# A change to a kernel

A Trainium2 kernel in raw Bass. Each change is traced through the code before it is run; then its result is given, and at the end why.

## The inputs

From the reference program:

~~~python
D_MODEL = 1024
BATCH = 1
SEQ = 256
DEPTH = 2
NORM_EPS = 1e-6
D_FF = 256 * ((8 * D_MODEL // 3 + 255) // 256)
CHUNK = 64
MIX_W = D_MODEL
M_DH = 64
M_W = MIX_W // 4
M_HEADS = M_W // M_DH
R_DH = 64
R_W = MIX_W // 4
R_HEADS = R_W // R_DH
ROPE_BASE = 10000.0
G_DH = 128
G_W = MIX_W - M_W - R_W
G_HEADS = G_W // G_DH
CONV_K = 4
IN_SIZES = (M_W, M_W, M_W, M_W, M_HEADS, M_HEADS,
            R_W, R_W, R_W, R_W,
            G_W, G_W, G_W, G_W, G_HEADS, G_HEADS)
IN_W = sum(IN_SIZES)
D_MIX = D_MODEL
GLA_HEADS = 4
GLA_WIDTH = D_MIX // 2
GLA_DV = GLA_WIDTH // GLA_HEADS
GLA_DK = GLA_DV // 2
GLA_GATE_RANK = 16
GLA_GATE_NORMALIZER = 16.0
SGU_WIDTH = D_MIX - GLA_WIDTH
SGU_GROUPS = 4
SGU_GROUP_DIM = SGU_WIDTH // SGU_GROUPS
SGU_WINDOW = 128
COL_Q = GLA_HEADS * GLA_DK
COL_K = GLA_HEADS * GLA_DK
COL_V = GLA_WIDTH
COL_R = GLA_WIDTH
COL_A = GLA_GATE_RANK
COL_SU = SGU_WIDTH
COL_SV = SGU_WIDTH
PEER_HEADS = 8
PEER_NKEYS = 128
PEER_TOPK = 16
PEER_DQ = 256
def setup_inputs(seed=0):
    out = dict(first_inputs(seed))
    for name, value in second_inputs(seed + 1).items():
        if name != "x":
            out[name + "_2"] = value
    return out
def setup_inputs(seed=0):
    import zlib
    import numpy as np
    out = dict(_drawn_inputs(seed))
    spreads = {}
    factors = {'m_i_bias': 64.0,
     'm_out_norm': 4.452,
     'r_out_norm': 4.469,
     'g_out_norm': 3.413,
     'ffn2_norm': 3.595,
     'b_gate_2': 4.482,
     'gla_norm_g_2': 7.229,
     'sgu_ln_g_2': 7.656,
     'sgu_ln_b_2': 18.335,
     'sgu_b_2': 17.37}
    for name, (base, spread) in spreads.items():
        noise = np.random.default_rng([zlib.crc32(name.encode()), seed]).standard_normal(out[name].shape)
        drawn = base * np.exp(spread * noise) if base else spread * noise
        out[name] = __import__('jax').numpy.asarray(drawn.astype(out[name].dtype))
    for name, factor in factors.items():
        out[name] = (out[name] * factor).astype(out[name].dtype)
    return out
~~~

## The kernel

This version passes the check below. Parts that the changes do not touch are left out, as marked.

~~~python
from contextlib import ExitStack
import numpy as np
import concourse.bass as bass
from concourse import mybir
F32 = mybir.dt.float32
U32 = mybir.dt.uint32
F32R = mybir.dt.float32r
F16 = mybir.dt.float16
ALU = mybir.AluOpType
ACT = mybir.ActivationFunctionType
AX_X = mybir.AxisListType.X
P = 128
D = 1024
T = 256
NB = T // P
DC = D // P
DEPTH = 2
D_FF = 2816
FT = D_FF // P
# ... lines 20 to 22 left out
NKEYS = 128
# ... lines 24 to 30 left out
LEVELS = 7
# ... lines 32 to 40 left out
C_ID, C_TRI, C_ONE, C_IOTA = 0, 128, 256, 384
C_N = C_IOTA + 128
C_RET, C_COS, C_SIN, C_N1 = 0, 1024, 1088, 1152
# ... lines 44 to 77 left out
    for part, stages in parts:
# ... lines 79 to 85 left out
def build_program(nc, x, stream, consts, consts1, levels, p1, p2, swt, wa, wgu, rows1, rows2, rows3, out):
    ctx = ExitStack()
    with ctx:
        def sem(name):
            return ctx.enter_context(nc.semaphore(name))
# ... lines 91 to 101 left out
        xcs = at("xsp", place, [P, DC, 2, T], F32R)
        xsp = xcs.rearrange("p c s t -> p s c t")
# ... lines 104 to 110 left out
        acts = at("acts", place + 8192 + 4 * 1536, [P, 4, P])
# ... lines 112 to 116 left out
        hsp = at("hsp", place, [P, 2, 2, T], F32R)
# ... lines 118 to 128 left out
        st = at("st", place, [P, 32])
# ... lines 130 to 138 left out
        ACC = [ctx.enter_context(nc.psum_tensor(f"acc{i}", [P, 512], F32)) for i in range(4)]
        ident = cst[:, C_ID:C_ID + 128]
# ... lines 141 to 158 left out
        masks = area(LEVELS, P)
        def lvl(n):
            return masks[:, n, :]
# ... lines 162 to 164 left out
        cst1 = area(C_N1)
# ... lines 166 to 169 left out
        tok = area(NB, 1792)
# ... lines 171 to 195 left out
        rope = area(NB, 512)
        ropt = area(4, 512)
# ... lines 198 to 203 left out
        NT = area(4, NB, P)
        XI = area(8, P)
# ... lines 206 to 219 left out
        TI = over(xs[:, 0:1, :], "p (a t) -> p a t", a=8, t=P)
        WI = over(xs[:, 1:2, :], "p (a t) -> p a t", a=8, t=P)
# ... lines 222 to 227 stand in the diff
        swt_sb = area(4, P)
        wa_sb = area(DC, 16)
# ... lines 230 to 254 left out
        job_done = sem("job_done")
        tok_taken = sem("tok_taken")
# ... lines 257 to 290 left out
        act_low = sem("act_low")
        xsp_high = sem("xsp_high")
        rows_free = sem("rows_free")
        side_free = sem("side_free")
        named = {}
        def ev(name):
            if name not in named:
                named[name] = sem(name)
            return named[name]
        def halves(a, n):
            if len(a.shape) == 3:
                a = a.rearrange("p m t -> p (m t)")
            return a.rearrange("p (k r s) -> p k r s", r=2, s=1 << n)
        class Group:
            def __init__(self, part, name):
                self.k, self.j, self.u = BASE[part, name]
            def bank(self, q):
                return W[(self.k + q) % 4]
            def claim(self, pe, q, it=0):
                n = (self.k + q) // 4
                if n > 0:
                    pe.wait_ge(bank_free[(self.k + q) % 4], n + it)
            def ready(self, eng, q):
                eng.wait_ge(job_done, self.j + q + 1)
            def ready_unit(self, eng, i, it=0):
                eng.wait_ge(unit_done, self.u + i + 1 + it)
            def free(self, ins, q):
                ins.then_inc(bank_free[(self.k + q) % 4], 1)
            def freed(self, eng, q, it=0):
                eng.wait_ge(bank_free[(self.k + q) % 4], (self.k + q) // 4 + 1 + it)
            def unit(self, pe, i, it=0):
                n = self.u + i
                pe.wait_ge(low_done, n + 1 + it)
                return wsp[:, n % SPLIT, :, :]
        class Pairs(Group):
            def bank(self, c):
                return W[(self.k + c // 2) % 4][:, T * (c % 2):T * (c % 2) + T]
            def both(self, c):
                return W[(self.k + c // 2) % 4][:, :]
            def free(self, ins, c, n=1):
                ins.then_inc(bank_free[(self.k + c // 2) % 4], n)
            def freed(self, eng, c):
                eng.wait_ge(bank_free[(self.k + c // 2) % 4], (self.k + c // 2) // 4 + 1 + c % 2)
# ... lines 334 to 342 left out
        class Splitter:
            def __init__(self, eng, high):
                self.eng, self.high, self.next = eng, high, 0
            def one(self, n, it=0, body=6):
                src, dst = ring[:, n % RING, :], wsp[:, n % SPLIT, :, :]
                if self.high:
# ... lines 349 to 351 left out
                    self.eng.activation(dst[:, 0, :], src, ACT.Copy).then_inc(high_done, 1)
# ... lines 353 to 356 left out
            def upto(self, n):
                while self.next <= min(n, UNITS - 1):
                    self.one(self.next)
                    self.next += 1
        TILES = 2 * DEPTH * FT
# ... lines 362 to 375 left out
        def _(sp):
# ... lines 377 to 395 left out
            def act_out(U, l, j, q, it=0):
# ... lines 397 to 400 left out
                else:
                    sp.dma_start(second_rows[l][j][:, P:T], acts[:, j % 4, :]).then_inc(acts_slot[j % 4], 16)
            def second_back(l, j, it=0):
                if j >= 4:
                    sp.wait_ge(gated, NKEYS * l + j - 3 + it * UNITS_BODY)
# ... lines 406 to 454 left out
        def serve(pool, a, times=1):
            for _ in range(times):
                served[0] += 1
                pool.wait_ge(ev("square_ready"), served[0])
                pool.tensor_tensor(a, a, mhalf.broadcast_to(a.shape), ALU.pow).then_inc(ev("rsqrt_ready"), 1)
        def pool_mix1(pool, step, part, l):
            serve(pool, st[:, 2:3])
            serve(pool, st[:, 3:4])
            pool.wait_ge(ev("mrow_ready"), l + 1)
            pool.dma_start(row_dram[l], mrow[0:4, :]).then_inc(rows_out, 16)
            serve(pool, kn)
# ... lines 466 to 482 stand in the diff
                    .then_inc(zeroed, 16)
            pool.wait_ge(ev("conv_silu"), 3 * l + 3)
# ... lines 485 to 487 left out
            for _ in range(2):
# ... lines 489 to 491 left out
        def _(pool):
# ... lines 493 to 499 left out
            for l in range(DEPTH):
                serve(pool, st[:, 2:3])
                serve(pool, st[:, 3:4])
                if l == 0:
                    pool.dma_start(masks, levels[LEVELS:2 * LEVELS].rearrange("n p t -> p n t")).then_inc(const_in, 16)
                    pool.dma_start(cst1, consts1).then_inc(const_in, 16)
                    pool.dma_start(pr2[:, :, :], p2.rearrange("l p n -> p l n")).then_inc(const_in, 16)
                    pool.wait_ge(const_in, 48)
                    load_rows(rows2[0, 0], rows2[0, 1])
# ... lines 509 to 514 stand in the diff
            serve(pool, st[:, 3:4])
# ... lines 516 to 523 stand in the diff
                pool.wait_ge(rows_free, 3 * l + 1)
                load_rows(rows3[l, 0], rows3[l, 1])
                pool.wait_ge(ev("bc_ready"), l + 1)
                for m in range(LEVELS + 1):
                    s = 1 << m
                    if m >= 2:
                        pool.wait_ge(ev("lv_exp"), (LEVELS + 1) * l + m - 1)
# ... lines 531 to 548 left out
                with pool.Fori(0, POOL_LOWS // RING) as it:
                    for n in range(first, first + RING):
                        pool.wait_ge(high_done, n + 1 + RING * it)
                        dst = wsp[:, n % SPLIT, :, :]
                        pool.tensor_tensor(dst[:, 1, :], ring[:, n % RING, :], dst[:, 0, :].bitcast(F32), ALU.subtract)                            .then_inc(low_done, 1)
# ... lines 554 to 563 left out
                pool.wait_ge(scattered, ROUND * PH * (l + 1))
                pool.wait_ge(g_done, GROUPS * (l + 1))
                pool.dma_start(h, saved).then_inc(h_back, 16)
# ... lines 567 to 572 stand in the diff
        def _(pe):
            PARTS = ((0, 0), (0, 1), (1, 0))
            def busy_bank(G, q, n):
                G.claim(pe, q)
                for _ in range(n):
                    pe.matmul(G.bank(q)[:, :], lhsT=xsp[:, 0, 6, 0:128],
# ... lines 579 to 598 left out
            def norm_xT(part, src, first, second, busy, between=None):
# ... lines 600 to 611 left out
                if between is not None:
                    acc_claim(pe, between)
                    for _ in range(5):
                        pe.matmul(ACC[0][:, :], lhsT=xsp[:, 0, 6, 0:128],
                                  rhs=xcs[:, 4, :, :].rearrange("p s t -> p (s t)"), start=True, stop=True)
                for c in range(DC):
                    if c == 0:
                        pe.wait_ge(ev(second[0]), second[1])
                    elif c == DC // 2:
# ... lines 621 to 626 stand in the diff
                busy_bank(G, 3, busy)
                for q in range(n):
# ... lines 629 to 634 left out
                    mm.then_inc(job_done, 1)
                return G
            def down_unit(G, i, act, first, last, it=0):
                w = G.unit(pe, i, it)
                for b in range(NB):
                    order = [(m, n) for n in range(2) for m in range(3)] if last else [(m, n) for m in range(3) for n in range(2)]
                    for m, n in order:
                        pa, pw = PARTS[m]
                        mm = pe.matmul(ACC[2 * b + n][:, :], lhsT=act[:, pa, 128 * b:128 * b + 128],
                                       rhs=w[:, pw, 512 * n:512 * n + 512],
                                       start=(first and m == 0), stop=(last and m == 2))
                        if last and m == 2 and n == 0:
                            mm.then_inc(ev("half_block"), 1)
# ... lines 648 to 657 stand in the diff
                            mm = pe.matmul(ACC[2 * b + n][:, :], lhsT=acts[u][:, pa, 128 * b:128 * b + 128],
                                           rhs=ws[u][:, pw, 512 * n:512 * n + 512], start=False, stop=(u == 1 and m == 2))
                            if u and m == 2 and n == 0:
                                mm.then_inc(ev("half_block"), 1)
                        if b:
                            mm.then_inc(unit_done, 1)
                        elif u:
                            mm.then_inc(ev("first_block"), 1)
            def ffn(part, n, tiles):
# ... lines 667 to 673 left out
                def down(t, first, last, it=0):
                    pe.wait_ge(act_low, tiles + t + 1 + 2 * it)
# ... lines 676 to 689 left out
            def mix1(part, l):
# ... lines 691 to 698 left out
                def tokens(t):
# ... lines 700 to 702 left out
                    elif i == 0 and g >= 2:
                        pe.wait_ge(tok_taken, 8 * l + 2 * (g - 1))
# ... lines 705 to 721 left out
                mm.then_inc(job_done, 1)
# ... lines 723 to 729 left out
                mm.then_inc(job_done, 1)
# ... lines 731 to 739 left out
                pe.matmul(o[:, 20:24], lhsT=ones, rhs=cg[:, 1, 4:8], start=True, stop=True).then_inc(job_done, 1)
# ... lines 741 to 746 left out
                mm.then_inc(job_done, 1)
                def head_sums(name, sq_):
# ... lines 749 to 754 left out
                    mm.then_inc(job_done, 1)
# ... lines 756 to 758 left out
                def spread(name, src, first, n):
                    G = Group(part, name)
                    for q in range(2):
# ... lines 762 to 767 left out
                        mm.then_inc(job_done, 1)
# ... lines 769 to 776 left out
                mm.then_inc(job_done, 1)
# ... lines 778 to 782 left out
                mm.then_inc(job_done, 1)
                def pair_products(name, first):
                    G = Group(part, name)
                    for q in range(2):
# ... lines 787 to 793 left out
                        mm.then_inc(job_done, 1)
# ... lines 795 to 800 left out
                bb, inv0 = Group(part, "bb"), Group(part, "inv0")
                n8 = NT.rearrange("p h b t -> p (h b) t")
                for half in range(2):
                    bb.freed(pe, half)
                    inv0.claim(pe, half)
                    for m in range(4):
                        mm = pe.transpose(inv0.bank(half)[:, 128 * m:128 * m + 128], n8[:, 4 * half + m, :], ident)
                    mm.then_inc(job_done, 1)
                tokens(0)
# ... lines 810 to 846 stand in the diff
                        i = 2 * n + q
                        G.claim(pe, q)
                        for b in range(NB):
                            t = slice(128 * b, 128 * b + 128)
                            pe.transpose(G.bank(q)[:, 128 * b:128 * b + 128], cT[:, 4 + i, t], ident)
                            mm = pe.transpose(G.bank(q)[:, 256 + 128 * b:384 + 128 * b], cT[:, 8 + i, t], ident)
                        mm.then_inc(job_done, 1)
                def head_scores(name, qk, q0, k0, pair):
# ... lines 855 to 857 left out
                    for b in range(NB):
                        for i in (2 * pair, 2 * pair + 1):
# ... lines 860 to 863 left out
                            else:
                                pe.matmul(G.bank(i)[:, 256:384], lhsT=kh[:, 128:256], rhs=qh[:, 128:256],
                                          start=True, stop=True).then_inc(job_done, 1)
                def head_out(name, p, v, n, of):
                    G, scores = Group(part, name), Group(part, of)
                    for b in range(NB):
# ... lines 870 to 877 left out
                        mm.then_inc(job_done, 1)
# ... lines 879 to 911 left out
                pe.wait_ge(ev("rope_ready"), l + 1)
                for q in range(4):
# ... lines 914 to 918 left out
                    mm.then_inc(job_done, 1)
                pe.wait_ge(tok_taken, 8 * l + 4)
# ... lines 921 to 932 left out
                def heads(name, pairs):
# ... lines 934 to 939 left out
                    mm.then_inc(job_done, 1)
# ... lines 941 to 946 left out
                pe.wait_ge(tok_taken, 8 * l + 6)
# ... lines 948 to 963 left out
                pe.wait_ge(tok_taken, 8 * (l + 1))
                G = Group(part, "wout0")
                for c in range(4):
                    Y0.freed(pe, c)
                    down_unit(G, c, xsp[:, :, c, :], c == 0, False)
                Y1 = make_xT(part, y, "yT1", ("y_ready", l + 1), 4, 4)
                G = Group(part, "wout1")
# ... lines 971 to 979 stand in the diff
                G.claim(pe, 0)
                pe.wait_ge(ev("wa_low"), l + 1)
                for c in range(DC):
                    X.freed(pe, c)
                    for m, (px, pw) in enumerate(PARTS):
                        mm = pe.matmul(G.bank(0)[0:16, 0:T], lhsT=w16[:, pw, 16 * c:16 * c + 16], rhs=xsp[:, px, c, :],
                                       start=(c == 0 and m == 0), stop=(c == DC - 1 and m == 2))
                mm.then_inc(job_done, 1)
                S, G, QK4 = G, Group(part, "logg"), Group(part, "tt")
                for q in range(4):
                    QK4.claim(pe, q)
                    product_unit(QK4, q, QK4.bank(q)[:, 0:T])
                    if q == 0:
# ... lines 993 to 998 left out
                        mm.then_inc(job_done, 1)
                K = Group(part, "tok")
                taken = 8 * (DEPTH + l)
                def tokens(t):
# ... lines 1003 to 1005 left out
                    elif i == 0 and g >= 2:
                        pe.wait_ge(tok_taken, taken + 2 * (g - 1))
# ... lines 1008 to 1016 left out
                def diagonal():
# ... lines 1018 to 1022 left out
                    for m in range(2):
                        for b in range(NB):
                            for odd in range(2):
# ... lines 1026 to 1029 left out
                                if m and b:
                                    mm.then_inc(job_done, 1)
                def level_products(n):
                    G = Group(part, f"lvl{n}")
                    pe.wait_ge(ev("lv_ready"), (LEVELS + 1) * l + n + 1)
                    G.claim(pe, 0)
                    G.claim(pe, 1)
                    for m in range(2):
                        for b in range(NB if n < LEVELS else 1):
                            for odd in range(2):
# ... lines 1040 to 1047 left out
                                if m and (b or n == LEVELS):
                                    mm.then_inc(job_done, 1)
# ... lines 1050 to 1058 left out
                pe.wait_ge(tok_taken, taken + 2)
                L.freed(pe, 0)
                L.freed(pe, 1)
                for b in range(NB):
# ... lines 1063 to 1069 left out
                    mm.then_inc(job_done, 1)
# ... lines 1071 to 1076 left out
                for b in range(NB):
# ... lines 1078 to 1081 left out
                    mm.then_inc(job_done, 1)
                pe.wait_ge(tok_taken, taken + 8)
                G = Group(part, "wout")
                for c in range(4):
                    Y0.freed(pe, c)
                    down_unit(G, c, ysp[:, :, c, :], c == 0, False)
                Y1 = make_xT(part, y, "yT1", ("y_ready", DEPTH + l + 1), 4, 4)
# ... lines 1089 to 1097 stand in the diff
                for q in range(16):
                    G.claim(pe, q)
# ... lines 1100 to 1103 left out
                for b in range(NB):
                    for i in range(PH):
# ... lines 1106 to 1114 left out
                        if b and i % 2:
                            mm.then_inc(job_done, 1)
# ... lines 1117 to 1129 left out
                mm.then_inc(job_done, 1)
# ... lines 1131 to 1148 left out
                def value_unit(i, first, last, it=None):
                    n = 0 if it is None else it
                    pe.wait_ge(act_low, n * 6 + (TILES + NKEYS * l + i + 1))
                    down_unit(G, i, hsp[:, i % 2, :, :], first, last, 6 * n)
                value_unit(0, True, False)
                value_unit(1, False, False)
                with pe.Fori(0, 20) as it:
                    for q in range(6):
# ... lines 1157 to 1164 stand in the diff
                mix1(f"mix1{l}", l)
                ffn(f"ffn2{l}", 3 * l + 3, (2 * l + 1) * FT)
            for l in range(DEPTH):
# ... lines 1168 to 1170 left out
        def _(act):
            step = Chain(act, act_step)
            split = Splitter(act, True)
            def xsp_highs(part, name, gain, first=0, n=DC, dst=xsp):
                G = Group(part, name)
                for q in range(n):
                    c = first + q
                    G.ready(act, q)
                    act.activation(dst[:, 0, c, :], G.bank(q)[:, 0:T], ACT.Copy,
                                   scale=1.0 if gain is None else gain[:, c:c + 1]).then_inc(xsp_high, 1)
            def x_highs(part, gain):
                G = Pairs(part, "xT")
                for c in range(0, DC, 2):
                    G.ready(act, c + 1)
                    if gain is not None:
                        for d in (c, c + 1):
                            act.activation(xsp[:, 0, d, :], G.bank(d), ACT.Copy, scale=gain[:, d:d + 1]).then_inc(xsp_high, 1)
# ... lines 1188 to 1198 left out
            def squares(before=None, ahead=None):
                for b in range(NB):
                    if b and ahead is not None:
                        split.upto(ahead)
                    for n in range(2):
# ... lines 1204 to 1212 left out
                        act.activation(xs[:, b, s], h[:, b, s], ACT.Square, scale=1.0 / 32,
                                       accum_out=st[:, 8 + 2 * b + n:9 + 2 * b + n]).then_inc(ev("sumsq_half"), 1)
# ... lines 1215 to 1223 left out
            def ffn(part, l, gain, before, tiles):
# ... lines 1225 to 1236 left out
                def high(t, it=0):
# ... lines 1238 to 1240 left out
                    act.activation(hsp[:, t % 2, 0, :], prod[:, t % 2, :], ACT.Copy).then_inc(act_high, 1)
# ... lines 1242 to 1259 left out
            def mix1(part, l):
                act.wait_ge(const_in, 48)
                act.activation(w16[:, 0, :], pr1[:, l, P_W16:P_W16 + 128], ACT.Copy).then_inc(ev("w16_high"), 1)
# ... lines 1263 to 1327 left out
                K = Group(part, "tok")
                def turned(n):
# ... lines 1330 to 1337 stand in the diff
                        o = ACC[2 * (g % 2) + b]
                        if g == 0:
                            ins = act.activation(tok[:, b, 256:768], o[:, :], ACT.Copy)
                        elif g == 1:
                            act.activation(vaug[:, b, :, 0:64], o[:, 0:256].rearrange("p (h d) -> p h d", h=4), ACT.Copy)
                            ins = act.activation(tok[:, b, 0:256], o[:, 256:512], ACT.Sigmoid)
# ... lines 1344 to 1348 left out
                        ins.then_inc(tok_taken, 1)
                def keys_values(n):
# ... lines 1351 to 1354 left out
                    for q in range(2):
                        i = 2 * n + q
                        G.ready(act, q)
                        act.activation(kd[:, i, :], G.bank(q)[:, 0:128], ACT.Copy, scale=kel[:, i:i + 1])
                        for b in range(NB):
                            act.activation(kbe[:, i, b, :], G.bank(q)[:, 128 * b:128 * b + 128], ACT.Copy,
                                           scale=kfac[:, b, i:i + 1])
# ... lines 1362 to 1370 stand in the diff
                       .then_inc(ev("ew_ready"), 1)
# ... lines 1372 to 1384 stand in the diff
                turned(4)
                split.upto(K.u + 12)
                G = Group(part, "rtr")
                for q in range(4):
                    G.ready(act, q)
# ... lines 1390 to 1425 left out
            def mix2(part, l):
                act.wait_ge(ev("wa_in"), 16 * (l + 1))
                act.activation(w16[:, 0, :], wa_sb.rearrange("p c n -> p (c n)"), ACT.Copy).then_inc(ev("wa_high"), 1)
# ... lines 1429 to 1444 left out
                def decays(m):
                    act.wait_ge(ev("diff_ready"), (LEVELS + 1) * l + m + 1)
                    if m >= 2:
                        act.wait_ge(ev("lv_ready"), (LEVELS + 1) * l + m - 1)
                    act.activation(lv_e[:, m % 2], dff[:, m % 2], ACT.Exp, scale=1.0 / 16.0).then_inc(ev("lv_exp"), 1)
                def taken(g):
                    func, at = ((ACT.Copy, 0), (ACT.Silu, 512), (ACT.Gelu, 1536), (ACT.Gelu, 1024))[g]
                    K.ready_unit(act, 4 * g + 3)
                    for b in range(NB):
                        act.activation(tok2[:, b, at:at + 512], ACC[2 * (g % 2) + b][:, :], func).then_inc(tok_taken, 1)
# ... lines 1455 to 1474 left out
            def peer(part, l):
# ... lines 1476 to 1511 left out
                def stage(j, it=0):
                    act.wait_ge(gated, it * 6 + (NKEYS * l + j + 1))
# ... lines 1514 to 1556 left out
        def _(dve):
# ... lines 1558 to 1640 left out
            def ffn(part, l, gain, tiles):
# ... lines 1642 to 1649 left out
                def up(t, it=0):
# ... lines 1651 to 1655 left out
                    if tiles + t >= 2:
                        dve.wait_ge(act_low, tiles + t - 1 + 2 * it)
                    tt(prod[:, t % 2, :], usum, sil[:, t % 2, :], ALU.mult).then_inc(prod_done, 1)
                def low(t, it=0):
                    dve.wait_ge(prod_done, tiles + t + 1 + 2 * it)
                    dve.wait_ge(act_high, tiles + t + 1 + 2 * it)
                    tt(hsp[:, t % 2, 1, :], prod[:, t % 2, :], hsp[:, t % 2, 0, :].bitcast(F32), ALU.subtract)\
                        .then_inc(act_low, 1)
# ... lines 1664 to 1705 left out
            def mix1(part, l):
# ... lines 1707 to 1745 left out
                tt(el, gl, cs[:, :, 4:8], ALU.subtract).then_inc(ev("gcols_ready"), 1)
# ... lines 1747 to 1815 left out
                K = Group(part, "tok")
                def halves(name):
                    G = Group(part, name)
                    for half in range(2):
# ... lines 1820 to 1837 stand in the diff
                split.upto(K.u + 4)
                subtract(1)
                dve.wait_ge(bm_in, 16 * (l + 1))
                for a in range(4):
                    ins = ts(ew[:, a, 256:384], ew[:, a, 128:256], pk[:, 1, a:a + 1], 0.0, ALU.subtract, ALU.max)
# ... lines 1843 to 1852 left out
                tri4 = tri.unsqueeze(1).broadcast_to([P, 4, P])
                tt(ew[:, :, 0:128], ew[:, :, 0:128], tri4, ALU.mult)
                step(tt(ew[:, :, 256:384], ew[:, :, 256:384], tri4, ALU.mult))
                split.upto(K.u + 7)
# ... lines 1857 to 1872 stand in the diff
                masked(6)
                split.upto(K.u + 14)
                subtract(6)
# ... lines 1876 to 1905 left out
                head_norms(Group(part, "rout"), 0, 64, EPS1, lambda b: y[:, b, 256:512], lambda b: tok[:, b, 1024:1280],
                           (ropt[:, 2], ropt[:, 3]), ssq).then_inc(ev("half_y"), 1)
# ... lines 1908 to 1933 left out
            def layer_norm(n, part=None, last=None):
# ... lines 1935 to 1975 left out
                if part is None:
                    dve.memset(st[:, 31:32], 0.0).then_inc(side_free, 1)
# ... lines 1978 to 1994 left out
                dve.memset(st[:, 31:32], 0.0).then_inc(rows_free, 1)
                dve.memset(st[:, 30:31], 0.0).then_inc(ev("ln_ready"), 1)
            def mix2(part, l):
# ... lines 1998 to 2021 left out
                def level(n):
                    dve.wait_ge(ev("lv_exp"), (LEVELS + 1) * l + n + 1)
# ... lines 2024 to 2034 left out
                def gather(n):
                    G = Group(part, f"lvl{n}")
                    s = 1 << n
                    for odd in range(2):
# ... lines 2039 to 2042 left out
                        else:
                            o = G.bank(odd)[:, 0:256].rearrange("p (h k s) -> p h k s", h=4, s=s)
                            mask = lvl(n).rearrange("p (k r s) -> p k r s", r=2, s=s)[:, :, 1, :]
                            to = at_[:, odd].rearrange("p h (k r s) -> p h k r s", r=2, s=s)[:, :, :, 1, :]
# ... lines 2047 to 2059 left out
                dve.tensor_copy(st[:, 29:30], ident[:, 0:1]).then_inc(ev("at_ready"), 1)
# ... lines 2061 to 2064 left out
                dve.wait_ge(tok_taken, base + 4)
# ... lines 2066 to 2117 left out
            def peer(part, l):
# ... lines 2119 to 2197 left out
                dve.memset(st[:, 31:32], 0.0).then_inc(acc_free, 1)
# ... lines 2199 to 2269 left out
                def gate(j, it=0):
                    dve.wait_ge(back_in[j % 4], 16 * (NKEYS // 4) * l + 16 * (j // 4 + 1) + 48 * it)
                    a = arena[:, bass.ds(it * (12 * T) + j * T, T)]
                    tt(a, a, back[j % 4], ALU.mult).then_inc(gated, 1)
                def low(j, it=0):
                    dve.wait_ge(act_high, it * 12 + (TILES + NKEYS * l + j + 1))
                    tt(hsp[:, j % 2, 1, :], arena[:, bass.ds(it * (12 * T) + j * T, T)],
                       hsp[:, j % 2, 0, :].bitcast(F32), ALU.subtract).then_inc(act_low, 1)
# ... lines 2278 to 2301 left out
                dve.memset(st[:, 31:32], 0.0).then_inc(side_free, 1)
# ... lines 2303 to 2316 left out
def tables():
# ... lines 2318 to 2322 left out
    masks = np.zeros((LEVELS, P, P), np.float32)
    for n in range(LEVELS):
        s = 1 << n
# ... lines 2326 to 2331 stand in the diff
        for b in range(2):
            rel = i[None, :] + 128.0 * b - i[:, None]
# ... lines 2334 to 2348 left out
def lay_out(v):
    units = np.empty((UNITS, P, 1024), np.float32)
    first = {n: u for n, (_, _, u) in BASE.items()}
    def put(part, name, a, i=0, step=1):
# ... lines 2353 to 2366 left out
    wa = np.zeros((DEPTH, P, DC, 16), np.float32)
# ... lines 2368 to 2392 left out
        wa[l] = s[4].reshape(DC, P, 16).transpose(1, 0, 2)
# ... lines 2394 to 2426 left out
~~~

## The check

Each version is built for the chip and then run in the instruction-level simulator with its race detector on. The run must end, and the outputs must be finite and agree with the reference within bounds. A version can fail by a data race, a semaphore race, a deadlock, NaN or inf, wrong values, a read of memory that it has not written, or a refusal by the build. The simulator fills memory that was never written with NaN and refuses most reads of bytes that still belong to an earlier tile.

## Change 1, to the kernel above

~~~diff
--- before.py
+++ after.py
@@ -222,6 +222,11 @@
         u0 = over(rope[:, 0:1, :], "p (a t) -> p a t", a=4, t=P)
         uv1 = over(rope[:, 1:2, :], "p (a t) -> p a t", a=4, t=P)
         mo = over(vaug, "p (b h d) -> p b h d", b=NB, h=4, d=65)
+        XC = XI.rearrange("p (f e) t -> p f (e t)", f=2)[:, :, 0:128].rearrange("p f (g t) -> p f g t", g=2)
+        WC = WI.rearrange("p (f e) t -> p f (e t)", f=2)[:, :, 0:256].rearrange("p f (g t) -> p f g t", g=2)
+        NG, TG = (a.rearrange("p (f e) t -> p f (e t)", f=2)[:, :, 256:512].rearrange("p f (a t) -> p f a t", a=4) for a in (WI, XI))
+        def side(a, n, odd):
+            return a.rearrange("p (k r s) -> p k r s", r=2, s=1 << n)[:, :, odd, :]
         wT = tok[:, 0, 256:768].rearrange("p (a t) -> p a t", a=4)
         S1 = tok[:, 1, 256:768].rearrange("p (a t) -> p a t", a=4)
         used[0] = mark
@@ -466,17 +471,6 @@
             pool.wait_ge(rows_out, 16 * (l + 1))
             pool.dma_start(ew[:, :, 0:T], row_dram[l].partition_broadcast(P)).then_inc(bm_in, 16)
             serve(pool, qn)
-            pool.wait_ge(tok_taken, 8 * l + 2)
-            qk = tok[:, :, 256:768].rearrange("p b (h m j) -> p b h m j", h=8, m=2)
-            ro = rope.rearrange("p b (h m j) -> p b h m j", h=8, m=2)
-            cos = cst1[:, C_COS:C_COS + 64].rearrange("p (b j) -> p b j", b=NB).unsqueeze(2).broadcast_to([P, NB, 8, 32])
-            sin = cst1[:, C_SIN:C_SIN + 64].rearrange("p (b j) -> p b j", b=NB).unsqueeze(2).broadcast_to([P, NB, 8, 32])
-            r4 = [ropt[:, m, :].rearrange("p (b h j) -> p b h j", b=NB, h=8) for m in range(4)]
-            for m, (half, table) in enumerate(((0, cos), (1, sin), (0, sin), (1, cos))):
-                ins = pool.tensor_tensor(r4[m], qk[:, :, :, half, :], table, ALU.mult)
-            step(ins)
-            pool.tensor_tensor(ro[:, :, :, 0, :], r4[0], r4[1], ALU.subtract)
-            pool.tensor_tensor(ro[:, :, :, 1, :], r4[2], r4[3], ALU.add).then_inc(ev("rope_ready"), 1)
             to_clear = second_dram[l].rearrange("(r k p t) o -> r p k (t o)", r=ZEROED, p=P, t=T)
             for r in range(ZEROED):
                 pool.dma_start(to_clear[r][:, :, 0:P], back0[:, 0:P].unsqueeze(1).broadcast_to([P, NKEYS // ZEROED, P]))\
@@ -509,6 +503,9 @@
                 pool_mix1(pool, step, f"mix1{l}", l)
                 serve(pool, st[:, 2:3])
                 serve(pool, st[:, 3:4])
+            def load_wa(l):
+                pool.wait_ge(side_free, l + 1)
+                pool.dma_start(wa_sb, wa[l]).then_inc(ev("wa_in"), 16)
             h_added(pool, f"mix1{DEPTH - 1}")
             pool.dma_start(final_row, rows1.partition_broadcast(P)).then_inc(side_in, 16)
             serve(pool, st[:, 2:3])
@@ -516,8 +513,8 @@
             serve(pool, moments[:, 0, 1:2])
             serve(pool, moments[:, 1, 1:2])
             for l in range(DEPTH):
-                pool.wait_ge(side_free, l + 1)
-                pool.dma_start(wa_sb, wa[l]).then_inc(ev("wa_in"), 16)
+                if l == 0:
+                    load_wa(0)
                 pool.dma_start(swt_sb, swt[l]).then_inc(side_in, 16)
                 pool.dma_start(masks, levels[0:LEVELS].rearrange("n p t -> p n t")).then_inc(side_in, 16)
                 pool.dma_start(wgu_sb, wgu[l]).then_inc(side_in, 16)
@@ -567,6 +564,8 @@
                 for s in range(4):
                     pool.wait_ge(acts_slot[s], 16 * (l + 1) * spills(s))
                 load_rows(rows2[2 * l + 2, 0], rows2[2 * l + 2, 1])
+                if l + 1 < DEPTH:
+                    load_wa(l + 1)
                 serve(pool, moments[:, 0, 1:2])
                 serve(pool, moments[:, 1, 1:2])
         @block.tensor
@@ -621,6 +620,10 @@
                         pe.wait_ge(ev(second[0]), second[1] + 1)
                     pe.transpose(G.bank(c)[:, 128:256], src[:, 1, 128 * c:128 * c + 128], ident)\
                       .then_inc(job_done, 1)
+                if between is not None:
+                    for _ in range(4):
+                        pe.matmul(ACC[0][:, :], lhsT=xsp[:, 0, 6, 0:128],
+                                  rhs=xcs[:, 4, :, :].rearrange("p s t -> p (s t)"), start=True, stop=True)
                 return G
             def make_xT(part, src, name, count, first=0, n=DC, busy=0):
                 G = Group(part, name)
@@ -648,10 +651,13 @@
                     if last and b == 0:
                         mm.then_inc(ev("first_block"), 1)
                 mm.then_inc(unit_done, 1)
-            def last_units(G, i, acts):
-                ws = [G.unit(pe, i, 0), G.unit(pe, i + 1, 0)]
+            def last_units(G, i, acts, made):
+                ws = []
                 for b in range(NB):
                     for u in range(2):
+                        if b == 0:
+                            made(u)
+                            ws.append(G.unit(pe, i + u, 0))
                         order = [(m, n) for n in range(2) for m in range(3)] if u else [(m, n) for m in range(3) for n in range(2)]
                         for m, n in order:
                             pa, pw = PARTS[m]
@@ -810,37 +816,55 @@
                 pe.wait_ge(ev("gsqq_ready"), l + 1)
                 head_sums("qsum", gsqq)
                 def turn(n):
-                    made = inv0 if n == 0 else Group(part, f"add{n}")
                     G = Group(part, f"turn{n}")
+                    if n == LEVELS - 2:
+                        for r in range(2):
+                            Group(part, f"add{n}").freed(pe, r)
                     for half in range(2):
-                        made.freed(pe, half)
+                        if n < LEVELS - 2:
+                            pe.wait_ge(ev("tg_ready"), 10 * l + 2 * n + half + 1)
                         G.claim(pe, half)
-                        for m in range(4):
-                            mm = pe.transpose(G.bank(half)[:, 128 * m:128 * m + 128], TI[:, 4 * half + m, :], ident)
+                        if n < LEVELS - 2:
+                            for p in range(2):
+                                mm = pe.transpose(G.bank(half)[:, 128 * p:128 * p + 128],
+                                                  TG[:, half, 2 * p:2 * p + 2, :].rearrange("p a t -> p (a t)"), ident)
+                        else:
+                            for m in range(4):
+                                mm = pe.transpose(G.bank(half)[:, 128 * m:128 * m + 128], TI[:, 4 * half + m, :], ident)
                         mm.then_inc(job_done, 1)
                 def mul(n):
                     made = inv0 if n == 1 else Group(part, f"add{n - 1}")
                     G = Group(part, f"mul{n}")
+                    if n < LEVELS - 1:
+                        pe.wait_ge(ev("ng_ready"), (LEVELS - 2) * l + n)
                     for half in range(2):
                         made.freed(pe, half)
+                    for half in range(2):
                         G.claim(pe, half)
                         for m in range(4):
                             a = 4 * half + m
-                            mm = pe.matmul(G.bank(half)[:, 128 * m:128 * m + 128], lhsT=n8[:, a, :], rhs=TI[:, a, :],
-                                           start=True, stop=True)
+                            p, r = (m // 2, 64 * (m % 2)) if n < LEVELS - 1 else (m, 64)
+                            mm = pe.matmul(G.bank(half)[r:r + 64, 64 * p:64 * p + 64], lhsT=NG[:, half, m, :] if n < LEVELS - 1 else n8[:, a, 64:128],
+                                           rhs=side(TI[:, a, :], n, 0), start=True, stop=True)
                         mm.then_inc(job_done, 1)
                 def add(n):
                     masked, turned, G = Group(part, f"mul{n}"), Group(part, f"turn{n - 1}"), Group(part, f"add{n}")
-                    lhs, rhs = (WI, XI) if n < LEVELS - 1 else (XI, WI)
                     for half in range(2):
                         masked.freed(pe, half)
                         turned.freed(pe, half)
                         G.claim(pe, half)
-                        for m in range(4):
-                            a = 4 * half + m
-                            mm = pe.matmul(G.bank(half)[:, 128 * m:128 * m + 128], lhsT=lhs[:, a, :], rhs=rhs[:, a, :],
-                                           start=True, stop=True)
-                        mm.then_inc(job_done, 1)
+                    for pair in range(4):
+                        for r in range(2):
+                            a = 2 * pair + r
+                            if n < LEVELS - 1:
+                                s = slice(64 * r, 64 * r + 64)
+                                mm = pe.matmul(G.bank(r)[:, 64 * pair:64 * pair + 64], lhsT=WC[s, pair // 2, pair % 2, :],
+                                               rhs=XC[s, pair // 2, pair % 2, :], start=True, stop=True)
+                            else:
+                                mm = pe.matmul(G.bank(r)[0:64, 64 * pair:64 * pair + 64], lhsT=XI[64:128, a, 0:64],
+                                               rhs=WI[64:128, a, 64:128], start=True, stop=True)
+                            if pair == 3:
+                                mm.then_inc(job_done, 1)
                 def keys_values(n):
                     G = Group(part, f"gtr{n}")
                     for q in range(2):
@@ -971,9 +995,7 @@
                 for c in range(2):
                     Y1.freed(pe, c)
                     down_unit(G, c, xsp[:, :, 4 + c, :], False, False)
-                for c in range(2, 4):
-                    Y1.freed(pe, c)
-                last_units(G, 2, (xsp[:, :, 6, :], xsp[:, :, 7, :]))
+                last_units(G, 2, (xsp[:, :, 6, :], xsp[:, :, 7, :]), lambda u: Y1.freed(pe, 2 + u))
             def mix2(part, l):
                 X = norm_xT(part, h, ("ln_first", 2 * l + 1), ("ln_half", 4 * l + 1), 10 if l else 30, part)
                 G = Group(part, "small")
@@ -1089,9 +1111,7 @@
                 for c in range(4, 6):
                     Y1.freed(pe, c - 4)
                     down_unit(G, c, xsp[:, :, c, :], False, False)
-                for c in range(6, 8):
-                    Y1.freed(pe, c - 4)
-                last_units(G, 6, (xsp[:, :, 6, :], xsp[:, :, 7, :]))
+                last_units(G, 6, (xsp[:, :, 6, :], xsp[:, :, 7, :]), lambda u: Y1.freed(pe, 2 + u))
             def peer(part, l):
                 X = norm_xT(part, h, ("ln_first", 2 * l + 2), ("ln_half", 4 * l + 3), 10, part + "s")
                 G = Group(part, "tt")
@@ -1157,8 +1177,8 @@
                         value_unit(2 + q, False, False, it)
                 for q in range(122, 126):
                     value_unit(q, False, False)
-                pe.wait_ge(act_low, TILES + NKEYS * (l + 1))
-                last_units(G, 126, (hsp[:, 0, :, :], hsp[:, 1, :, :]))
+                last_units(G, 126, (hsp[:, 0, :, :], hsp[:, 1, :, :]),
+                           lambda u: pe.wait_ge(act_low, TILES + NKEYS * l + 127 + u))
             pe.wait_ge(first_in, 32)
             for l in range(DEPTH):
                 ffn(f"ffn1{l}", 3 * l + 1, 2 * l * FT)
@@ -1330,8 +1350,22 @@
                     G = Group(part, f"turn{n}")
                     for half in range(2):
                         G.ready(act, half)
-                        G.free(act.activation(WI[:, 4 * half:4 * half + 4, :].rearrange("p a t -> p (a t)"),
-                                              G.bank(half)[:, :], ACT.Copy), half)
+                        if n < LEVELS - 2:
+                            G.free(act.activation(WC[:, half].rearrange("p g t -> p (g t)"), G.bank(half)[:, 0:256], ACT.Copy), half)
+                        else:
+                            G.free(act.activation(WI[:, 4 * half:4 * half + 4, :].rearrange("p a t -> p (a t)"),
+                                                  G.bank(half)[:, :], ACT.Copy), half)
+                def odd_rows(n):
+                    if n == 1:
+                        for half in range(2):
+                            Group(part, "bb").freed(act, half)
+                    else:
+                        Group(part, f"mul{n - 1}").ready(act, 1)
+                    for half in range(2):
+                        ins = act.activation(NG[:, half].rearrange("p a (k s) -> p a k s", s=1 << n),
+                                             NT.rearrange("p h b t -> p (h b) t")[:, 4 * half:4 * half + 4, :]
+                                             .rearrange("p a (k r s) -> p a k r s", r=2, s=1 << n)[:, :, :, 1, :], ACT.Copy)
+                    ins.then_inc(ev("ng_ready"), 1)
                 def taken(g):
                     K.ready_unit(act, 4 * g + 3)
                     for b in range(NB):
@@ -1362,9 +1396,11 @@
                             ins = act.activation(vb[:, i, b, :], G.bank(q)[:, 256 + 128 * b:384 + 128 * b], ACT.Copy,
                                                  scale=bet[:, b, i:i + 1])
                         G.free(ins, q)
+                odd_rows(1)
                 split.upto(K.u + 3)
                 turned(0)
                 split.upto(K.u + 4)
+                odd_rows(2)
                 for q in range(2):
                     act.wait_ge(ev("ew_made"), 2 * l + q + 1)
                     act.activation(ew[:, 2 * q:2 * q + 2, :], ew[:, 2 * q:2 * q + 2, :], ACT.Exp, scale=-1.0)\
@@ -1372,13 +1408,17 @@
                 split.upto(K.u + 5)
                 turned(1)
                 split.upto(K.u + 6)
+                odd_rows(3)
                 taken(0)
                 keys_values(0)
                 split.upto(K.u + 7)
                 turned(2)
+                split.upto(K.u + 8)
+                odd_rows(4)
                 split.upto(K.u + 9)
                 turned(3)
                 split.upto(K.u + 10)
+                odd_rows(5)
                 taken(1)
                 keys_values(1)
                 split.upto(K.u + 11)
@@ -1820,18 +1860,51 @@
                         G.ready(dve, half)
                         yield G, half, G.bank(half)[:, :].rearrange("p (a t) -> p a t", a=4), slice(4 * half, 4 * half + 4)
                 def masked(n):
-                    for G, half, o, a in halves(f"mul{n}"):
-                        G.free(tt(XI[:, a, :], o, lvl(n).unsqueeze(1).broadcast_to([P, 4, P]), ALU.mult), half)
+                    G = Group(part, f"mul{n}")
+                    for half in range(2):
+                        G.ready(dve, half)
+                        if n < LEVELS - 1:
+                            o = G.bank(half)[:, 0:128].rearrange("p (g t) -> p g t", g=2)
+                            G.free(tt(XC[:, half], o, lvl(n)[:, 0:64].unsqueeze(1).broadcast_to([P, 2, 64]), ALU.mult), half)
+                        else:
+                            o = G.bank(half)[64:128, 0:256].rearrange("p (a t) -> p a t", a=4)
+                            G.free(dve.tensor_copy(XI[64:128, 4 * half:4 * half + 4, 0:64], o), half)
+                qk = tok[:, :, 256:768].rearrange("p b (h m j) -> p b h m j", h=8, m=2)
+                ro = rope.rearrange("p b (h m j) -> p b h m j", h=8, m=2)
+                turns = [cst1[:, c:c + 64].rearrange("p (b j) -> p b j", b=NB).unsqueeze(2).broadcast_to([P, NB, 8, 32])
+                         for c in (C_COS, C_SIN)]
+                r4 = [ropt[:, m, :].rearrange("p (b h j) -> p b h j", b=NB, h=8) for m in range(4)]
+                def rope_products(first, end):
+                    dve.wait_ge(tok_taken, 8 * l + 2)
+                    for m in range(first, end):
+                        tt(r4[m], qk[:, :, :, (0, 1, 0, 1)[m], :], turns[(0, 1, 1, 0)[m]], ALU.mult)
+                def odd_columns(G, n):
+                    for half in range(2):
+                        G.freed(dve, half)
+                    for half in range(2):
+                        dve.tensor_copy(TG[:, half].rearrange("p a (k s) -> p a k s", s=1 << n),
+                                        TI[:, 4 * half:4 * half + 4, :].rearrange("p a (k r s) -> p a k r s", r=2, s=1 << n)[:, :, :, 1, :])\
+                            .then_inc(ev("tg_ready"), 1)
                 def subtract(n):
-                    buf = TI if n < LEVELS - 1 else WI
-                    for G, half, o, a in halves(f"add{n}"):
-                        if n == LEVELS - 1:
-                            Group(part, "turn5").freed(dve, half)
-                        G.free(tt(buf[:, a, :], buf[:, a, :], o, ALU.subtract), half)
+                    G = Group(part, f"add{n}")
+                    for r in range(2):
+                        G.ready(dve, r)
+                        if n < LEVELS - 1:
+                            o = G.bank(r)[:, 0:256].rearrange("p (a k s) -> p a k s", a=4, s=1 << n)
+                            to = TI.rearrange("p (a e) (k r s) -> p e a k r s", e=2, r=2, s=1 << n)[:, r, :, :, 0, :]
+                        else:
+                            for half in range(2):
+                                Group(part, "turn5").freed(dve, half)
+                            o = G.bank(r)[0:64, 0:256].rearrange("p (a t) -> p a t", a=4)
+                            to = WI.rearrange("p (a e) t -> p e a t", e=2)[0:64, r, :, 64:128]
+                        G.free(tt(to, to, o, ALU.subtract), r)
+                    if n < LEVELS - 2:
+                        odd_columns(G, n + 1)
                 split.upto(K.u + 2)
                 for G, half, o, a in halves("inv0"):
                     step(tt(XI[:, a, :], o, lvl(0).unsqueeze(1).broadcast_to([P, 4, P]), ALU.mult))
                     G.free(tt(TI[:, a, :], ident.unsqueeze(1).broadcast_to([P, 4, P]), XI[:, a, :], ALU.subtract), half)
+                odd_columns(Group(part, "inv0"), 1)
                 split.upto(K.u + 3)
                 rsqrt_sums("qsum", qn, 128.0)
                 masked(1)
@@ -1857,16 +1930,21 @@
                 masked(3)
                 split.upto(K.u + 8)
                 subtract(3)
+                rope_products(0, 2)
                 G = Group(part, "msc")
                 for i in range(4):
                     G.ready(dve, i)
                     G.free(tt(pm[:, i, :], G.bank(i)[:, 0:384], ew[:, i, :], ALU.mult), i)
                 split.upto(K.u + 9)
                 masked(4)
+                rope_products(2, 4)
                 split.upto(K.u + 10)
                 subtract(4)
                 split.upto(K.u + 11)
                 masked(5)
+                step(dve.memset(st[:, 31:32], 0.0))
+                tt(ro[:, :, :, 0, :], r4[0], r4[1], ALU.subtract)
+                tt(ro[:, :, :, 1, :], r4[2], r4[3], ALU.add).then_inc(ev("rope_ready"), 1)
                 split.upto(K.u + 12)
                 subtract(5)
                 split.upto(K.u + 13)
@@ -2326,6 +2404,9 @@
         m = (i[:, None] // (2 * s) == i[None, :] // (2 * s)) & (i[:, None] % (2 * s) < s) & (i[None, :] % (2 * s) >= s)
         masks[n] = m
     masks = np.concatenate([masks, masks.transpose(0, 2, 1)])
+    for n in range(1, LEVELS):
+        masks[LEVELS + n] = 0.0
+        masks[LEVELS + n, :, 0:64] = (i[:, None] % 64 >> n) == (i[None, 0:64] >> n)
     c1 = np.zeros((P, C_N1), np.float32)
     for a in range(4):
         lg = np.log1p(-np.exp2(-5.0 - a))
~~~

### Trace

1. The hunks, in diff order.
   - Views: `XC` and `TG` lie in `XI`, `WC` and `NG` in `WI`; `side` is new.
   - Pool `pool_mix1`: rope arithmetic removed, with its `tok_taken` wait.
   - Pool: `load_wa` holds the `side_free` wait and the `wa_sb` DMA. For l=1 it moves to the end of the preceding loop pass.
   - PE `norm_xT`: four extra matmuls into `ACC[0]` after the transposes, if `between` is given.
   - PE `last_units`: callback `made(u)` replaces the waits before it.
   - PE `turn`, `mul`, `add`: compact 64-wide products, semaphores `tg_ready` and `ng_ready`.
   - ACT: compact `turned`, new `odd_rows`.
   - DVE: compact `masked` and `subtract`, `odd_columns`, rope moved here.
   - Tables: masks LEVELS+1 to LEVELS+6 rewritten in compact form.

2. Views. Per half f, `XI` holds 512 floats: `XC` is 0:128 and `TG` is 256:512 (4×64). In `WI`, `WC` is 0:256 (2×128) and `NG` is 256:512. No pair overlaps. `masked(6)` writes `XI[64:128, a, 0:64]`, which covers some of `TG`. The last reader of `TG` is `turn(4)`, and PE runs `mul(6)` after it, so the ready wait covers that. `turned(5)` fills all of `WI`. `turn(5)` waits for `add5` freed, so `mul(5)` has already read `NG`.

3. Algebra at n=1, s=2. `NG` holds the odd columns of N^T, so `mul` gives (odd rows of N)·TI[even columns], a 64×64 block at `bank(half)[r:r+64, 64*p:...]` with a=4·half+2p+r/64. The mask `(i % 64 >> n) == (j >> n)` keeps the same 2s-block. `turn(0)` transposes two 64-column groups of `TG` together, so partitions 64r.. of `WC` hold the odd columns of block a=4f+2g+r. `add` uses `WC[s]` and `XC[s]`, both starting at partition 64r, and pair=2f+g gives a=2·pair+r. `subtract` takes blocks with e=r and even columns only. All indices agree. A middle level, n=3, changes only s to 8.

4. Last level, n=6. `lhsT=n8[:, a, 64:128]` against TI columns 0:64 gives X in partitions 64:128. Then `XI[64:128,a,0:64]`^T · `WI[64:128,a,64:128]` is the upper-right block of the transposed correction, subtracted from `WI[0:64, a, 64:128]`. PSUM and SBUF operands share partition ranges, so the values hold.

5. Do different row tiles meet in a PSUM bank? The Trainium skill's PSUM page says two TensorE writes from different row tiles of one tiling mode into one bank × quadrant collide. In `add` before the last level, r=0 (rows 0-63) goes to `bank(0)` and r=1 (rows 64-127) to `bank(1)`. They use separate banks. Every product here is one `start=True` matmul, so no accumulation bits matter.

6. Counts. `odd_columns` runs after inv0 and after `subtract(1..4)`: 5 calls × 2 = 10, matching `10 * l + 2 * n + half + 1`. `turn(0)` waits for 1 and 2, `turn(4)` for 9 and 10. `odd_rows(1..5)` increments once each, matching `(LEVELS - 2) * l + n`. `odd_columns` reads TI after `G.freed(dve, half)`, which orders DVE behind its own write. `odd_rows(n)` for n≥2 waits for `mul{n-1}` half 1, so `NG` is no longer being read.

7. Can `odd_rows` deadlock? `odd_rows(2)` follows ACT's `upto(K.u + 4)`. DVE runs `masked(1)` before its own `upto(K.u + 4)`, so PE cannot need that unit before `mul(1)`. `odd_rows(5)` after K.u+10 waits for mul4, which DVE consumes before its `upto(K.u + 10)`. The PE call order itself is left out, but these printed positions are consistent.

8. Rope on DVE. `rope_products` waits for `tok_taken` 8l+2, both increments of `taken(0)`. ACT reaches that after `odd_rows(3)`, which needs only mul2. The four products precede `step(dve.memset(...))`, so the later combinations read finished data. `rope_ready` keeps one increment per layer. Patterns have three free dimensions, as the removed Pool ones had.

9. `load_wa(1)` now precedes the two `serve` calls. Does the second `side_free` increment depend on those serves? The printed increment stands after the gate code, but the surrounding lines are left out. That stays undecided.

10. `last_units`. At b=0, u=0 it waits for unit 2 (`made(0)`), and at u=1 for `made(1)`. At b=1 both `ws` exist. In peer, `act_low` waits for TILES+128l+127 and then +128, exactly the final two values. This is sound.

11. The extra matmuls in `norm_xT`. They read `lhsT=xsp[:, 0, 6, 0:128]` and `rhs=xcs[:, 4, :, :]`, and `xsp = xcs.rearrange(...)` shows this is slice c=4, high and low, of the same buffer. Who writes these bytes next? In `mix2`, `X = norm_xT(part, h, ..., part)` has `between` set, and the following matmuls wait `X.freed(pe, c)` and read `xsp[:, px, c, :]`. So the transposed results are evacuated into `xsp`, slices 4 and 6 among them.

12. What does that evacuation wait for? The printed evacuators wait `G.ready(act, q)` or `G.ready(act, c + 1)`, i.e. `job_done >= j+q+1`, then write `xsp[:, 0, c, :]`. The increments sit on the transposes inside the c loop. The old dummy matmuls stood before that loop, so any `job_done` of this group implied their reads were finished. The new four are issued after the transpose of c=7, with no increment.

13. Run it by hand. PE finishes c=5, `job_done` reaches j+6, and ACT may write slice 4. c=7 gives j+8, and ACT may write slices 6 and 7. At that moment PE issues four 512-column matmuls reading slices 6 and 4. No semaphore orders the ACT write after them, and `acc_claim(pe, between)` before the loop guards only `ACC[0]`. The DVE low half of slice 4 is exposed likewise. The engines are separate queues, and PE program order holds back neither ACT nor DVE.

14. Could a later wait close it? `X.freed` makes PE wait for ACT/DVE, but only after the dummy reads are issued, so it does not hold the writers back. Values would survive, since `ACC[0]` is overwritten by a `start=True` product. The fault is therefore purely one of ordering. Peer repeats it with `part + "s"`.

15. Weighing. The compact inverse, rope move and `last_units` hold on the printed lines, and the `side_free` position is only a possible hang. The unordered read of `xsp`/`xcs` against its evacuation exists on every pass through mix2, first at l=0, before the moved `load_wa(1)` matters. The race detector is expected to report it as a data race.

Verdict before the run: it fails with a data race (chance of passing: 12 in 100).

### Result

The version failed with a data race.

~~~text
RaceCondition: Single-core race (core 0)
WRITE(xsp_54) without proper synchronization with prior op READ(xsp_54) which is PE instruction #6054, but this WRITE is only synchronized with PE instructions through #6048.
Prior Instruction I-6834 :  PE Matmult out=[dt.float32@acc0_set:[[512, 128], [1, 512]]] in=[dt.float32r@xsp_54_set+2048:[[4096, 128], [1, 512]], dt.float32r@xsp_54_set+3072:[[4096, 128], [1, 128]]] start_tensor_calc=True stop_tensor_calc=True tile_size=(128, 128) tile_position=(0, 0) 
Current Instruction I-14583 : ACT Activation out=[dt.float32r@xsp_54_set+2048:[[4096, 128], [512, 2], [1, 256]]] in=[dt.float32@work0_set:[[512, 128], [1, 512]], 0, 1, 0] func=ActivationFunctionType.Copy  update:S[xsp_high]+=2
~~~

## Trying a fix

Steps 11 to 13 found it. PE #6054 is one of the four matmuls, reading `xsp_54` at +2048 (slice 4) and +3072; ACT's copy from `work0` writes +2048, synchronized only through #6048. The matmuls need operands nobody rewrites: `ident` is such a constant.

~~~diff
--- before.py
+++ after.py
@@ -623,6 +623,5 @@
                 if between is not None:
                     for _ in range(4):
-                        pe.matmul(ACC[0][:, :], lhsT=xsp[:, 0, 6, 0:128],
-                                  rhs=xcs[:, 4, :, :].rearrange("p s t -> p (s t)"), start=True, stop=True)
+                        pe.matmul(ACC[0][:, 0:128], lhsT=ident, rhs=ident, start=True, stop=True)
                 return G
             def make_xT(part, src, name, count, first=0, n=DC, busy=0):
~~~

The four matmuls stay after the transposes but no longer touch `xsp`, so the evacuation needs no order behind them. `ident` is already read by those transposes, no semaphore count changes, and `ACC[0]` stays under the earlier claim, with its next product behind them in PE order. The remaining risk is a fault further on that the race hid, chiefly the moved `load_wa(1)` and its wait on `side_free`, whose surroundings are left out. A pass is likelier than not. Chance of passing: 77 in 100.

The patched version passed the check.

The run confirms that nothing else fails the check once the four matmuls read `ident`; the patched version was not run on a chip. The patch cures the fault: the matmuls stay after the transposes and add no wait. It gives up their width, 128 columns instead of 512. That nobody rewrites `ident` holds for the printed lines and is a guess for the others. The moved `load_wa(1)` passed, but no run tested it alone.

## Why change 1 failed

The rule comes from the message and the code: a wait on `job_done` orders only the PE work up to the increment it counts. An increment on a transpose inside the loop says nothing of reads issued after it. Before the change, the five filler matmuls stood ahead of the loop, so every `job_done` of the group came after their reads.

On a chip the racing values land only in `ACC[0]`, whose claim precedes the loop. As far as printed, `down_unit` opens with `start=(first and m == 0)` and overwrites, and ACT's data is unaffected. Likely only the checker objects, though the first consumer in mix2 is left out.

The trace in hindsight. The forecast was right, by the real cause; steps 11 to 13 decided it. Step 9's "The printed increment" is inexact: two increments of `side_free` are printed, the other in `layer_norm` under `if part is None`. Step 13's "The DVE low half of slice 4 is exposed likewise" rests on left-out lines, and the message names only ACT. Step 7 inferred its order from positions on other engines, with the PE call order left out. Step 10's "it waits for unit 2 (`made(0)`)" runs two waits together: `made(0)` waits for `Y1.freed(pe, 2)`, or in `peer` for `act_low`, while `G.unit(pe, i + u, 0)` waits for the unit, which is 2 only in `mix1`. Step 9 left open a possible hang from the moved `load_wa(1)`; the patched version keeps that move and ends, so the doubt is settled for this check. The compact inverse, the rope move and `last_units` also stand in the patched version.

To carry over. When reads are added after a producing loop, check whether the loop's consumers write the buffers that they read. If so, those writes and the added reads must be ordered, for instance by a wait of the writers on a later increment, since increments attached inside the loop do not cover reads issued after it.
